# A change to a kernel

A Trainium2 kernel in Tile. Each change is traced through the code before it is run; then its result is given, and at the end why.

## The inputs

From the reference program:

~~~python
D_MODEL = 1024
BATCH = 1
SEQ = 256
DEPTH = 2
MEM_LEN = 256
D_FF = 2816
LN_EPS = 1e-5
RMS_EPS = 1e-6
ROPE_THETA = 10000.0
DEEPNORM_ALPHA = (2 * DEPTH) ** 0.25
DEEPNORM_BETA = (8 * DEPTH) ** -0.25
Q_BLOCK = 128
NEG_INF = -1e30
N_BRANCHES = 4
GMLP_CHUNK = 128
GMLP_GROUPS = 4
GMLP_WIDTH = 512
GMLP_GROUP_DIM = GMLP_WIDTH // GMLP_GROUPS
CONV_WIDTH = 512
CONV_K = 3
MLA_HEADS = 8
MLA_Q_RANK = 256
MLA_KV_RANK = 128
MLA_NOPE = 64
MLA_ROPE = 32
MLA_V = 64
NSA_HEADS = 8
NSA_KV_GROUPS = 2
NSA_HPG = NSA_HEADS // NSA_KV_GROUPS
NSA_DIM = 64
NSA_KV_WIDTH = NSA_KV_GROUPS * NSA_DIM
CMP_BLOCK = 32
CMP_STRIDE = 16
SLC_BLOCK = 64
SLC_TOPK = 8
WINDOW = 512
XATTN_HEADS = 4
XATTN_DIM = 128
IN_SPLITS = (GMLP_WIDTH, GMLP_WIDTH,
             CONV_WIDTH, CONV_WIDTH, CONV_WIDTH,
             MLA_Q_RANK, MLA_KV_RANK, MLA_ROPE,
             NSA_HEADS * NSA_DIM) + (NSA_KV_WIDTH,) * 6 + (NSA_HEADS * 3,) + (D_MODEL,) * N_BRANCHES
IN_WIDTH = sum(IN_SPLITS)
def setup_inputs(seed=0):
    out = dict(first_inputs(seed))
    for name, value in second_inputs(seed + 1).items():
        if name != "x":
            out[name + "_2"] = value
    return out
def setup_inputs(seed=0):
    import zlib
    import numpy as np
    out = dict(_drawn_inputs(seed))
    spreads = {}
    factors = {'b_in': 5.232,
     'gmlp_ln_g': 8.0,
     'gmlp_ln_b': 8.0,
     'gmlp_bs': 8.0,
     'mla_qnorm_g': 8.0,
     'mla_kvnorm_g': 8.0,
     'nsa_pe_k': 25.384,
     'nsa_pe_v': 8.0,
     'ple_norm_2': 14.339,
     'gla_gate_bias_2': 3.507,
     'gla_head_norm_2': 3.908,
     'lru_conv_b_2': 3.083,
     'lru_ba_2': 64.0,
     'lru_bx_2': 42.167,
     'hgrn_lb_logits_2': 8.0,
     'hgrn_head_norm_2': 2.842}
    for name, (base, spread) in spreads.items():
        noise = np.random.default_rng([zlib.crc32(name.encode()), seed]).standard_normal(out[name].shape)
        drawn = base * np.exp(spread * noise) if base else spread * noise
        out[name] = __import__('jax').numpy.asarray(drawn.astype(out[name].dtype))
    for name, factor in factors.items():
        out[name] = (out[name] * factor).astype(out[name].dtype)
    return out
~~~

## The kernel

This version passes the check below. Parts that the changes do not touch are left out, as marked.

~~~python
from contextlib import ExitStack
import numpy as np
import concourse.bass as bass
import concourse.tile as tile
from concourse import mybir
F32 = mybir.dt.float32
F32R = mybir.dt.float32r
AF = mybir.ActivationFunctionType
ALU = mybir.AluOpType
AX = mybir.AxisListType
PSUM = bass.MemoryType.PSUM
P = 128
D = 1024
S = 256
D_FF = 2816
NEG = -1e30
ALPHA = 4.0 ** 0.25
LN_EPS = 1e-5
RMS_EPS = 1e-6
def _rope(pos, dim):
    inv = np.float32(10000.0) ** (-(np.arange(0, dim, 2, dtype=np.float32) / np.float32(dim)))
    ang = pos.astype(np.float32)[:, None] * inv.astype(np.float32)[None, :]
    c, s = np.cos(ang.astype(np.float64)), np.sin(ang.astype(np.float64))
    return np.concatenate([c, c], 1).astype(np.float32), np.concatenate([-s, s], 1).astype(np.float32)
def constants():
    pos = np.arange(S)
    c64, s64 = _rope(pos, 64)
    c32, s32 = _rope(pos, 32)
    rope = np.concatenate([c64, s64, c32, s32], 1)
    rope = np.ascontiguousarray(rope.reshape(2, P, 192).transpose(1, 0, 2))
    end = np.arange(15) * 16 + 31
    cc, cs = _rope(end, 64)
    crope = np.zeros((32, 256), np.float32)
    crope[:, 128:] = np.tile(np.eye(32), (1, 4))
    for g in range(2):
        crope[g * 16:g * 16 + 15, :64] = cc
        crope[g * 16:g * 16 + 15, 64:128] = cs
    i = np.arange(P)
    causal = np.zeros((P, 256), np.float32)
    causal[:, 128:] = np.where(i[None, :] <= i[:, None], 0.0, NEG)
    valid = np.zeros((P, 2, 32), np.float32)
    cmask = np.full((P, 2, 4, 32), NEG, np.float32)
    for t in range(2):
        v = end[None, :] <= (t * P + i)[:, None]
        for g in range(2):
            valid[:, t, g * 16:g * 16 + 15] = v
            for h in range(2):
                cmask[:, t, g * 2 + h, g * 16:g * 16 + 15] = np.where(v, 0.0, NEG)
    same = (i[:, None] // 64) == (i[None, :] // 64)
    tri = (same & (i[:, None] > i[None, :])).astype(np.float32)
    ind = (i[:, None] // 64 == np.arange(2)[None, :]).astype(np.float32)
    tril_t = (i[:, None] <= i[None, :]).astype(np.float32)
    return {
        "c_ident": np.eye(P, dtype=np.float32),
        "c_rope": rope,
        "c_crope": crope,
        "c_causal": causal,
        "c_valid": valid,
        "c_cmask": cmask.reshape(P, 2, 128),
        "c_tri": np.concatenate([tri, ind], 1),
        "c_tril": tril_t,
    }
def run_all(gen):
    for _ in gen:
        pass
def chain(*gens):
    for g in gens:
        yield from g
def weave(main, side, ratio):
    acc = 0.0
    for _ in main:
        acc += ratio
        while acc >= 1.0:
            acc -= 1.0
            next(side, None)
class Core:
    def __init__(self, tc, ctx, a):
        self.tc, self.a = tc, a
        nc = self.nc = tc.nc
        self.V, self.A, self.G, self.T = nc.vector, nc.scalar, nc.gpsimd, nc.tensor
        e = ctx.enter_context
        self.cst = e(tc.tile_pool(name="cst", bufs=1))
        self.wraw = e(tc.tile_pool(name="wraw", bufs=4))
        self.wsp = e(tc.tile_pool(name="wsp", bufs=8))
        self.xp = e(tc.tile_pool(name="xp", bufs=1))
        self.rp = e(tc.tile_pool(name="rp", bufs=2))
        self.gbp = e(tc.tile_pool(name="gbp", bufs=1))
        self.sc2 = e(tc.tile_pool(name="sc2", bufs=6))
        self.sc4 = e(tc.tile_pool(name="sc4", bufs=2))
        self.bp = e(tc.tile_pool(name="bp", bufs=11))
        self.biasp = e(tc.tile_pool(name="biasp", bufs=2))
        self.smp = e(tc.tile_pool(name="smp", bufs=5))
        self.accp = e(tc.tile_pool(name="accp", bufs=4, space=PSUM))
        self.atp = e(tc.tile_pool(name="atp", bufs=2, space=PSUM))
        self.tpp = e(tc.tile_pool(name="tpp", bufs=2, space=PSUM))
        self.ident = self.const("c_ident")
        self.mhalf = self.cst.tile([P, 32], F32, name="mhalf")
        self.V.memset(self.mhalf, -0.5)
        self.one = self.cst.tile([P, 1], F32, name="one")
        self.V.memset(self.one, 1.0)
    def const(self, name):
        src = self.a[name]
        t = self.cst.tile(list(src.shape), F32, tag=name, name=name)
        self.nc.sync.dma_start(out=t, in_=src)
        return t
    def bank(self, name="acc", n=512):
        return self.accp.tile([P, n], F32, tag="acc", name=name)
    def at(self, name="at"):
        return self.atp.tile([P, 512], F32, tag="at", name=name)
    def tp(self):
        return self.tpp.tile([P, 4, P], F32, tag="tp", name="tp")
    def blk(self, shape, dt=F32, name="blk"):
        return self.bp.tile(shape, dt, tag="blk", name=name)
    def s2(self, shape=None, name="s2"):
        return self.sc2.tile(shape or [P, 512], F32, tag="s2", name=name)
    def s4(self, shape=None, name="s4"):
        return self.sc4.tile(shape or [P, D], F32, tag="s4", name=name)
    def sm(self, n, name="sm"):
        return self.smp.tile([P, n], F32, tag="sm%d" % n, name=name)
    def new_x(self, t, name="x"):
        return self.rp.tile([P, D], F32, tag="x%d" % t, name="%s%d" % (name, t))
    def new_xT(self):
        return self.xp.tile([P, 8, 2, S], F32R, tag="xT", name="xT")
    def row_bcast(self, row, tag):
        n = row.shape[-1]
        g = self.gbp.tile([P, n], F32, tag=tag, name=tag)
        self.load_bcast(g, row)
        return g
    def load_bcast(self, dst, row):
        n = row.shape[-1]
        self.nc.sync.dma_start(out=dst, in_=row.rearrange("(o n) -> o n", o=1).broadcast_to([P, n]))
    def slot(self, parts, n):
        raw = self.wraw.tile([P, 1024], F32, tag="raw", name="raw")
        hi = self.wsp.tile([P, 1024], F32R, tag="whi", name="whi")
        lo = self.wsp.tile([P, 1024], F32R, tag="wlo", name="wlo")
        for view, src in parts(raw):
            self.nc.sync.dma_start(out=view, in_=src)
        m = n // 2
        for v in (slice(0, m), slice(m, n)):
            self.A.copy(hi[:, v], raw[:, v])
            self.V.tensor_sub(lo[:, v], raw[:, v], hi[:, v].bitcast(F32))
        return hi, lo
    def slot_kn(self, wv, k0, nk, c0, n):
        def parts(raw):
            yield raw[:, :nk * n].rearrange("p (k n) -> p k n", n=n), wv[:, k0:k0 + nk, c0:c0 + n]
        hi, lo = self.slot(parts, nk * n)
        r = lambda x: x[:, :nk * n].rearrange("p (k n) -> p k n", n=n)
        return r(hi), r(lo)
    def mm3(self, ps, xh, xl, wh, wl, start, stop):
        mm = self.T.matmul
        mm(ps, xh, wh, start=start, stop=False)
        mm(ps, xh, wl, start=False, stop=False)
        return mm(ps, xl, wh, start=False, stop=stop)
    def lin(self, X, nk, wv, c0, n, evac, order=(0, 1), kper=2):
        ps = [None, None]
        for t in order:
            ps[t] = self.bank("lin")
        for k0 in range(0, nk, kper):
            m = min(kper, nk - k0)
            wh, wl = self.slot_kn(wv, k0, m, c0, n)
            for t in order:
                for k in range(m):
                    xh, xl = X(k0 + k, t)
                    self.mm3(ps[t][:, :n], xh, xl, wh[:, k, :], wl[:, k, :], k0 + k == 0, k0 + k == nk - 1)
            yield
        for t in order:
            evac(t, ps[t][:, :n])
        yield
    def linT(self, XT, nk, wv, c0, m, evac):
        ps = self.bank("linT", 256)
        wh, wl = self.slot_kn(wv, 0, nk, c0, m)
        for k in range(nk):
            xh, xl = XT(k)
            mm = self.T.matmul
            mm(ps[:m, :], wh[:, k, :], xh, start=(k == 0), stop=False)
            mm(ps[:m, :], wh[:, k, :], xl, start=False, stop=False)
            mm(ps[:m, :], wl[:, k, :], xh, start=False, stop=(k == nk - 1))
        evac(ps[:m, :])
        yield
    def lin_rows(self, X, ks, wv, done, skew=6, mid=None, last=False):
        o = [[self.bank("o") for _ in range(2)] for _ in range(2)]
        ks = list(ks)
        def unit(w, kk, t, hs=(0, 1)):
            xh, xl = X(kk, t)
            for h in hs:
                sl = slice(h * 512, h * 512 + 512)
                mm = self.mm3(o[t][h], xh, xl, w[0][:, 0, sl], w[1][:, 0, sl], kk == ks[0], kk == ks[-1])
            return mm
        n = len(ks) - skew
        for kk in ks[:n]:
            if mid is not None and kk == ks[n // 2]:
                mid()
            w = self.slot_kn(wv, kk, 1, 0, D)
            for t in range(2):
                unit(w, kk, t)
            yield
        ws = [(self.slot_kn(wv, kk, 1, 0, D), kk) for kk in ks[n:]]
        for h in range(2):
            for w, kk in ws:
                mm = unit(w, kk, 0, (h,))
        yield
        done(0, o[0])
        with self.tc.issue_after(mm.ins):
            for hs in ((0,), (1,)) if last else ((0, 1),):
                for w, kk in ws:
                    unit(w, kk, 1, hs)
        yield
        done(1, o[1])
    def split_to(self, hi, lo, src):
        self.A.copy(hi, src)
        self.V.tensor_sub(lo, src, hi.bitcast(F32))
    def to_T(self, src, dst, nk):
        for b in range(0, nk, 4):
            n = min(4, nk - b)
            tp = self.tp()
            for j in range(n):
                self.T.transpose(tp[:, j, :], src[:, (b + j) * P:(b + j + 1) * P], self.ident)
            self.split_to(dst[:, b:b + n, 0, :], dst[:, b:b + n, 1, :], tp[:, :n, :])
    def rows_T(self, rows, tag):
        tot = sum(r.shape[0] for r in rows)
        ld = self.s2([P, P], name="rowld")
        i = 0
        for r in rows:
            n = r.shape[0]
            self.nc.sync.dma_start(out=ld[i:i + n, :], in_=r)
            i += n
        tp = self.tp()
        self.T.transpose(tp[:, 0, :tot], ld[:tot, :], self.ident[:tot, :tot])
        out = self.gbp.tile([P, tot], F32, tag=tag, name=tag)
        self.A.copy(out, tp[:, 0, :tot])
        return out
    def rsqrt(self, out, var, eps, on_v=False):
        n = out.shape[-1]
        (self.V if on_v else self.G).tensor_scalar_add(out, var, eps)
        self.G.tensor_tensor(out, out, self.mhalf[:, :n], op=ALU.pow)
    def layer_norm(self, t, x, o, c, G, B, xT):
        y = self.s4(name="lny")
        sm = self.sm(2, "sum")
        for h in range(2):
            sl = slice(h * 512, h * 512 + 512)
            self.V.scalar_tensor_tensor(y[:, sl], x[:, sl], ALPHA / c, o[h], op0=ALU.mult, op1=ALU.add,
                                        accum_out=sm[:, h:h + 1])
        mu = self.sm(2, "mu")
        self.V.tensor_add(mu[:, 0:1], sm[:, 0:1], sm[:, 1:2])
        self.V.tensor_scalar_mul(mu[:, 1:2], mu[:, 0:1], -1.0 / D)
        var = self.sm(1, "var")
        junk = self.s4(name="lnj")
        self.A.activation(junk, y, AF.Square, bias=mu[:, 1:2], accum_out=var)
        rs = self.sm(1, "rs")
        self.V.tensor_scalar(rs, var, 1.0 / D, LN_EPS / (c * c), op0=ALU.mult, op1=ALU.add)
        self.G.tensor_tensor(rs, rs, self.mhalf[:, 0:1], op=ALU.pow)
        xn = self.new_x(t)
        for h in range(2):
            sl = slice(h * 512, h * 512 + 512)
            self.V.scalar_tensor_tensor(xn[:, sl], y[:, sl], mu[:, 1:2], G[:, sl], op0=ALU.add, op1=ALU.mult)
            self.V.scalar_tensor_tensor(xn[:, sl], xn[:, sl], rs, B[:, sl], op0=ALU.mult, op1=ALU.add)
            if xT is not None:
                tp = self.tp()
                for j in range(4):
                    self.T.transpose(tp[:, j, :], xn[:, (4 * h + j) * P:(4 * h + j + 1) * P], self.ident)
                self.split_to(xT[:, 4 * h:4 * h + 4, 0, t * P:(t + 1) * P],
                              xT[:, 4 * h:4 * h + 4, 1, t * P:(t + 1) * P], tp)
        return xn
    def mean_sq(self, out, src, n):
        junk = self.s2(name="junk") if n <= 512 else self.s4(name="junk")
        self.A.activation(junk[:, :n], src, AF.Square, scale=float(n) ** -0.5, accum_out=out)
    def rms_prep(self, t, x, gcol, xT, parts=None):
        for h in range(2):
            if parts is not None:
                parts(h)
            tp = self.tp()
            for j in range(4):
                self.T.transpose(tp[:, j, :], x[:, (4 * h + j) * P:(4 * h + j + 1) * P], self.ident)
            for j in range(4):
                k = 4 * h + j
                hi, lo = [xT[:, k, i, t * P:(t + 1) * P] for i in range(2)]
                self.A.mul(hi, tp[:, j, :], gcol[:, k:k + 1])
                self.V.scalar_tensor_tensor(lo, tp[:, j, :], gcol[:, k:k + 1], hi.bitcast(F32),
                                            op0=ALU.mult, op1=ALU.subtract)
        return self.row_scale(t, x)
    def row_scale(self, t, x):
        ss = self.sm(1, "ss")
        self.mean_sq(ss, x, D)
        rs = self.rp.tile([P, 1], F32, tag="rs%d" % t, name="rs%d" % t)
        self.rsqrt(rs, ss, RMS_EPS)
        return rs
    @staticmethod
    def X_of(xT):
        return lambda k, t: (xT[:, k, 0, t * P:(t + 1) * P], xT[:, k, 1, t * P:(t + 1) * P])
    @staticmethod
    def XT_of(xT):
        return lambda k: (xT[:, k, 0, :], xT[:, k, 1, :])
    def ffn(self, xT, w1, w3, w2, done, rs=None, mid=None, pre=()):
        X = self.X_of(xT)
        w1v = w1.rearrange("(k p) c -> p k c", p=P)
        w3v = w3.rearrange("(k p) c -> p k c", p=P)
        gT, pre = [], list(pre)
        def glu(t, h1, h3, n):
            s = self.s2(name="silu")
            if rs is None:
                self.A.activation(s[:, :n], h1, AF.Silu)
                self.V.tensor_mul(s[:, :n], s[:, :n], h3)
            else:
                self.A.activation(s[:, :n], h1, AF.Silu, scale=rs[t])
                self.V.scalar_tensor_tensor(s[:, :n], h3, rs[t], s[:, :n], op0=ALU.mult, op1=ALU.mult)
            return s
        for c in range(5):
            h = [[self.bank("h") for _ in range(2)] for _ in range(2)]
            for i, wv in enumerate((w1v, w3v)):
                for k0 in range(0, 8, 2):
                    wh, wl = pre.pop(0) if pre else self.slot_kn(wv, k0, 2, c * 512, 512)
                    for t in range(2):
                        for k in range(2):
                            xh, xl = X(k0 + k, t)
                            mm = self.mm3(h[t][i], xh, xl, wh[:, k, :], wl[:, k, :], k0 + k == 0, k0 + k == 7)
                    if c and i == 0 and k0 == 0:
                        with self.tc.issue_after(mm.ins):
                            for t in range(2):
                                self.to_T(ss[t], gT[-1][t], 4)
                    yield
            gT.append([self.blk([P, 4, 2, P], F32R, "gT") for _ in range(2)])
            ss = [glu(t, h[t][0], h[t][1], 512) for t in range(2)]
        h = [self.at("ht") for _ in range(2)]
        for k0 in range(0, 8, 2):
            def parts(raw):
                v = raw.rearrange("p (k n) -> p k n", n=512)
                yield v[:, :, 0:256], w1v[:, k0:k0 + 2, 2560:2816]
                yield v[:, :, 256:512], w3v[:, k0:k0 + 2, 2560:2816]
            wh, wl = [w.rearrange("p (k n) -> p k n", n=512) for w in self.slot(parts, 1024)]
            for t in range(2):
                for k in range(2):
                    xh, xl = X(k0 + k, t)
                    mm = self.mm3(h[t], xh, xl, wh[:, k, :], wl[:, k, :], k0 + k == 0, k0 + k == 7)
            if k0 == 0:
                with self.tc.issue_after(mm.ins):
# ... lines 336 to 338 left out
        gl = self.blk([P, 2, 2, 2, P], F32R, "gT")
        gT.append([gl[:, 0], gl[:, 1]])
        for t in range(2):
            self.to_T(glu(t, h[t][:, 0:256], h[t][:, 256:512], 256), gl[:, t], 2)
        def GX(kk, t):
            g = gT[kk // 4][t]
            return g[:, kk % 4, 0, :], g[:, kk % 4, 1, :]
        yield from self.lin_rows(GX, range(22), w2.rearrange("(k p) c -> p k c", p=P), done, mid=mid)
    def rope(self, out, x, cc, ss, nh, d):
        p = x.shape[0]
        hd = d // 2
        ta = self.s4([P, nh, d], name="ropea")[:p]
        tb = self.s4([P, nh, d], name="ropeb")[:p]
        b = lambda v: v.unsqueeze(1).broadcast_to([p, nh, v.shape[-1]])
        self.V.tensor_mul(tb[:, :, 0:hd], x[:, :, hd:d], b(ss[:, 0:hd]))
        self.V.tensor_mul(tb[:, :, hd:d], x[:, :, 0:hd], b(ss[:, hd:d]))
        self.V.tensor_mul(ta, x, b(cc))
        for o, lo, n, rep in out:
            u, v = ta[:, lo:lo + n], tb[:, lo:lo + n]
            if rep:
                u, v = [w.unsqueeze(2).broadcast_to([p, n, rep, d]) for w in (u, v)]
            self.V.tensor_add(o, u, v)
    def attend(self, t, heads, q_of, k_of, v_of, scale, dv, finish):
# ... lines 362 to 364 left out
        mask = self.causal[:, 256 - w:256]
        for h0 in range(0, len(heads), per):
            hs = heads[h0:h0 + per]
            sp = self.at("sp")
# ... lines 369 to 372 left out
            for j in range(per):
                self.V.tensor_tensor_reduce(out=sm[:, j * w:(j + 1) * w], in0=sp[:, j * w:(j + 1) * w], in1=mask,
                                            scale=1.0, scalar=-3.0e38, op0=ALU.add, op1=ALU.max,
                                            accum_out=mx[:, j:j + 1])
            nb = self.sm(8, "nb")
# ... lines 378 to 396 left out
    def mla(self, l, zl, out):
# ... lines 398 to 401 left out
        kpet = self.gbp.tile([P, 2, 32], F32, tag="kpe", name="kpe")
        for t in range(2):
# ... lines 404 to 413 left out
            self.to_T(zn, lt, 3)
            latT.append(lt)
            kp = kpet[:, t]
            self.rope([(kp.unsqueeze(1), 0, 1, 0)], z[:, 384:416].unsqueeze(1),
                      self.ropet[:, t, 128:160], self.ropet[:, t, 160:192], 1, 32)
            kpe.append(kp)
            yield
        qm = [self.blk([P, 8, 96], name="qm") for _ in range(2)]
        uq = a["mla_wuq"][l].rearrange("(k p) c -> p k c", p=P)
        for c in range(2):
            def ev(t, ps):
                self.A.copy(qm[t][:, 4 * c:4 * c + 4, :], ps.rearrange("p (h d) -> p h d", d=96))
# ... lines 426 to 442 left out
            def ev(t, ps):
                v = ps.rearrange("p (h d) -> p h d", d=128)
                self.A.copy(km[t][:, 4 * c:4 * c + 4, 0:64], v[:, :, 0:64])
                self.A.copy(vm[:, t, 4 * c:4 * c + 4, :], v[:, :, 64:128])
# ... lines 447 to 456 left out
        for t in range(2):
            oc = self.s2([P, 8, 64], name="oc")
            def fin(hs, po, rec):
                n = len(hs)
                self.V.tensor_mul(oc[:, hs[0]:hs[0] + n, :], po, rec.unsqueeze(2).broadcast_to([P, n, 64]))
            yield from self.attend(t, list(range(8)), lambda h: qT[h // 4][:96, h % 4, t * P:(t + 1) * P],
# ... lines 463 to 467 left out
    def nsa(self, l, R, KC, VV, gate, out):
# ... lines 469 to 500 left out
        kcT = self.gbp.tile([P, 32], F32, tag="kcT", name="kcT")
        vb = self.gbp.tile([P, 4, 64], F32, tag="vb", name="vb")
        self.G.memset(vb, 0.0)
        for kv in range(2):
# ... lines 505 to 522 left out
            if kv == 0:
# ... lines 524 to 528 left out
                self.A.copy(kcT, tp[:, 0, :32])
            else:
                ps = self.at("vrep")
                self.T.matmul(ps[:, 0:64], self.crope[:, 128:256], kc, start=True, stop=True)
# ... lines 533 to 537 left out
        for t in range(2):
# ... lines 539 to 541 left out
            for r in range(2):
# ... lines 543 to 546 left out
                self.V.scalar_tensor_tensor(sf[:, r * P:(r + 1) * P], sp[:, 0:P], 0.125, self.cmask[:, t, :],
                                            op0=ALU.mult, op1=ALU.add)
            mx = self.sm(8, "mx")
            self.V.tensor_reduce(mx, s, axis=AX.X, op=ALU.max)
            self.V.tensor_sub(s, s, mx.unsqueeze(2).broadcast_to([P, 8, 32]))
            self.A.activation(sf, sf, AF.Exp)
            den = self.sm(8, "den")
            self.V.tensor_reduce(den, s, axis=AX.X, op=ALU.add)
            self.V.tensor_mul(s, s, self.valid[:, t, :].unsqueeze(1).broadcast_to([P, 8, 32]))
            tp = self.tp()
# ... lines 557 to 573 left out
        for t in range(2):
            for br in range(2):
                def fin(hs, po, rec):
                    self.V.tensor_mul(rec, rec, gate[t][:, hs[0]:hs[-1] + 1:2, 1 + br])
                    for j, h in enumerate(hs):
                        o = oc[t][:, h, :]
                        self.V.scalar_tensor_tensor(o, po[:, j, :], rec[:, j:j + 1], o, op0=ALU.mult, op1=ALU.add)
                def half(h):
                    return slice((h % 2) * 64, (h % 2) * 64 + 64)
                yield from self.attend(t, [0, 2, 4, 6, 1, 3, 5, 7], lambda h: qT[half(h), h // 2, t * P:(t + 1) * P],
                                       lambda h: kT[half(h), 2 * br + h // 4, :],
                                       lambda h, k: VV[k][:, br, h // 4, :], 0.125, 64, fin)
            res.append(self.blk([P, 4, 2, P], F32R, "resd"))
            self.to_T(oc[t].rearrange("p h d -> p (h d)"), res[t], 4)
            yield
        out["d"] = res
    def gmlp(self, l, u, v, res):
        a = self.a
        gb = self.s4([P, 2, 512], name="gm_gb")
        G, B = gb[:, 0], gb[:, 1]
# ... lines 594 to 604 left out
        for t in range(2):
# ... lines 606 to 611 left out
            self.V.scalar_tensor_tensor(v[t], v[t], mv[:, 0:1], G, op0=ALU.subtract, op1=ALU.mult)
            self.V.scalar_tensor_tensor(v[t], v[t], rs, B, op0=ALU.mult, op1=ALU.add)
            sp = self.at("gm")
            for g in range(4):
                self.T.matmul(sp[:, g * P:(g + 1) * P], wT[:, g, :], v[t][:, g * P:(g + 1) * P], start=True, stop=True)
            for g in range(4):
                gs = slice(g * P, (g + 1) * P)
                self.V.scalar_tensor_tensor(u[t][:, gs], sp[:, gs], bs[:, g:g + 1], u[t][:, gs],
                                            op0=ALU.add, op1=ALU.mult)
            yield
            self.to_T(u[t], res[t], 4)
            yield
    def mixing_prep(self, l):
        a = self.a
        if l == 0:
            for nm in ("rope", "crope", "causal", "valid", "cmask", "tri", "tril"):
                setattr(self, nm + "t" if nm == "rope" else nm, self.const("c_" + nm))
        rows = lambda v: v.rearrange("(n p) -> n p", p=P)
        self.cvec = self.rows_T([rows(a["b_in"][l][1024:2560]), rows(a["conv_w"][l].rearrange("k c -> (k c)"))], "cvec")
        self.peT = self.rows_T([a["nsa_pe_k"][l].rearrange("(m r) d -> m (r d)", r=2),
                                a["nsa_pe_v"][l].rearrange("(m r) d -> m (r d)", r=2)], "peT")
        self.gbs = self.rows_T([a["gmlp_bs"][l]], "gm_bs")
    def mixing(self, l, xT, done):
# ... lines 635 to 637 left out
        X, XT = self.X_of(xT), self.XT_of(xT)
        def bias(c0, n):
            b = self.biasp.tile([P, 512], F32, tag="bias", name="bias")
            self.load_bcast(b[:, :n], b_in[c0:c0 + n])
            return b
        def plain(c0, n, dst, order=(0, 1)):
            b = bias(c0, n)
            return self.lin(X, 8, wv, c0, n, lambda t, ps: self.V.tensor_add(dst[t], ps, b[:, :n]), order)
# ... lines 646 to 650 left out
        R = [self.blk([P, 12, 64], name="R") for _ in range(2)]
        KCt = self.blk([P, 2, 4, 2, 64], name="KC")
        KC = [KCt[:, 0], KCt[:, 1]]
        VVt = self.gbp.tile([P, 2, 2, 2, 64], F32, tag="VV", name="VV")
        VV = [VVt[:, 0], VVt[:, 1]]
        gatet = self.gbp.tile([P, 2, 8, 3], F32, tag="gate", name="gate")
        gate = [gatet[:, 0], gatet[:, 1]]
        side = chain(self.mla(l, zl, res), self.nsa(l, R, KC, VV, gate, res))
        def main():
            yield from plain(2976, 512, [R[t][:, 0:8, :].rearrange("p h d -> p (h d)") for t in range(2)])
            b1 = bias(3488, 512)
            def ev1(t, ps):
                f = lambda v, n: v.rearrange("p (g d) -> p g d", d=64).unsqueeze(2).broadcast_to([P, 4, n, 64])
                self.V.tensor_add(KC[t], f(ps[:, 0:256], 2), f(b1[:, 0:256], 2))
                self.V.tensor_add(R[t][:, 8:10, :].rearrange("p h d -> p (h d)"), ps[:, 256:384], b1[:, 256:384])
                self.V.tensor_add(VV[t][:, 0].rearrange("p h d -> p (h d)"), ps[:, 384:512], b1[:, 384:512])
            yield from self.lin(X, 8, wv, 3488, 512, ev1)
            b2 = bias(4000, 280)
            def ev2(t, ps):
                self.V.tensor_add(R[t][:, 10:12, :].rearrange("p h d -> p (h d)"), ps[:, 0:128], b2[:, 0:128])
                self.V.tensor_add(VV[t][:, 1].rearrange("p h d -> p (h d)"), ps[:, 128:256], b2[:, 128:256])
                g = gate[t].rearrange("p h c -> p (h c)")
                self.V.tensor_add(g, ps[:, 256:280], b2[:, 256:280])
                self.A.activation(g, g, AF.Tanh, scale=0.5)
                self.V.tensor_scalar(g, g, 1.0, 0.5, op0=ALU.add, op1=ALU.mult)
            yield from self.lin(X, 8, wv, 4000, 280, ev2)
        weave(main(), side, 0.5)
        resb = []
        def conv():
            for j in range(4):
                zc = {}
                def ev(nm):
                    def f(ps):
# ... lines 684 to 686 left out
                        elif nm == "h":
                            z = zc["z"] = self.s2([P, 258], name="cz")
                            self.G.memset(z[:, 0:2], 0.0)
                            self.V.scalar_tensor_tensor(z[:, 2:258], ps, cvec[:, 8 + j:9 + j], zc["c"],
                                                        op0=ALU.add, op1=ALU.mult)
                            y = zc["y"] = self.s2([P, S], name="cy")
                            self.V.tensor_scalar_mul(y, z[:, 0:256], cvec[:, 12 + j:13 + j])
                            for k in (1, 2):
                                self.V.scalar_tensor_tensor(y, z[:, k:k + 256], cvec[:, 12 + 4 * k + j:13 + 4 * k + j],
                                                            y, op0=ALU.mult, op1=ALU.add)
                        else:
                            y = zc["y"]
                            self.V.scalar_tensor_tensor(y, ps, cvec[:, j:j + 1], y, op0=ALU.add, op1=ALU.mult)
                            if j % 2 == 0:
                                resb.append(self.blk([P, 2, 2, S], F32R, "resb"))
                            r = resb[j // 2]
                            self.split_to(r[:, j % 2, 0, :], r[:, j % 2, 1, :], y)
# ... lines 704 to 708 left out
        def gates(i, h, th):
            c0 = 4280 + i * D + h * 512
            b = bias(c0, 512)
            def ev(t, ps):
                self.V.tensor_add(th[t], ps, b)
                self.A.activation(th[t], th[t], AF.Tanh, scale=0.5)
            return self.lin(X, 8, wv, c0, 512, ev)
        def branch(i, h, th, RX, wout):
            sl = slice(h * 512, h * 512 + 512)
            def ev(t, ps):
                if i == 1:
                    self.V.scalar_tensor_tensor(merged[t][:, sl], th[t], 1.0, ps, op0=ALU.add, op1=ALU.mult)
                else:
                    self.V.scalar_tensor_tensor(th[t], th[t], 1.0, ps, op0=ALU.add, op1=ALU.mult)
                    self.G.tensor_add(merged[t][:, sl], merged[t][:, sl], th[t])
            return self.lin(RX, 4, a[wout][l].rearrange("(k p) c -> p k c", p=P), h * 512, 512, ev)
# ... lines 725 to 728 left out
        def gated(i, RX, wo):
            for h in range(2):
                th = [self.s2(name="th") for _ in range(2)]
                yield from gates(i, h, th)
                yield from branch(i, h, th, RX, wo)
# ... lines 734 to 751 left out
        def merge(t, o):
            for h in range(2):
                sl = slice(h * 512, h * 512 + 512)
                self.V.scalar_tensor_tensor(thd[t][:, sl], thd[t][:, sl], 1.0, o[h], op0=ALU.add, op1=ALU.mult)
                self.V.tensor_add(merged[t][:, sl], merged[t][:, sl], thd[t][:, sl])
                tp = self.tp()
                for j in range(4):
                    self.T.transpose(tp[:, j, :], merged[t][:, (4 * h + j) * P:(4 * h + j + 1) * P], self.ident)
                self.split_to(mT[:, 4 * h:4 * h + 4, 0, t * P:(t + 1) * P],
                              mT[:, 4 * h:4 * h + 4, 1, t * P:(t + 1) * P], tp)
# ... lines 762 to 780 left out
    def mem_K(self, l, memT):
        kT = self.kx = self.blk([P, 4, S], name="xkT")
        kv = self.a["xattn_wk"][l].rearrange("(k p) c -> p k c", p=P)
        for h in range(4):
            yield from self.linT(lambda k: (memT[k // 2][:, k % 2, 0, :], memT[k // 2][:, k % 2, 1, :]), 8, kv, h * P, P,
                                 lambda ps: self.A.copy(kT[:, h, :], ps))
    def xattn(self, l, xT, memT, done):
# ... lines 788 to 790 left out
        M = lambda k, t: (memT[k // 2][:, k % 2, 0, t * P:(t + 1) * P], memT[k // 2][:, k % 2, 1, t * P:(t + 1) * P])
        vw = a["xattn_wv"][l].rearrange("(k p) c -> p k c", p=P)
        def mem_V(h):
            return self.lin(M, 8, vw, h * 256, 256, lambda t, ps: self.A.copy(vx[:, t, h * 256:h * 256 + 256], ps),
                            kper=4)
        run_all(mem_V(0))
        qT = self.blk([P, 4, S], name="xqT")
        def evq(t, ps):
            q = self.s2(name="xq")
            self.A.copy(q, ps)
            tp = self.tp()
            for h in range(4):
                self.T.transpose(tp[:, h, :], q[:, h * P:(h + 1) * P], self.ident)
            self.A.copy(qT[:, :, t * P:(t + 1) * P], tp)
# ... lines 805 to 808 left out
        def soft(t, g):
# ... lines 810 to 817 left out
            den = self.sm(2, "den2")
            pr = self.s2([P, 2, S], name="xp")
            for j in range(2):
                self.A.activation(pr[:, j, :], sp[:, j * S:(j + 1) * S], AF.Exp, bias=nb[:, j:j + 1], scale=scale,
# ... lines 822 to 832 left out
        def weigh(t, g):
            pT = pTs[t, g]
            po = self.at("xpo")
            for j in range(2):
                h = 2 * g + j
                for k in range(2):
                    self.T.matmul(po[:, j * P:(j + 1) * P], vx[:, k, h * P:(h + 1) * P], pT[:, 2 * j + k, :],
                                  start=(k == 0), stop=(k == 1))
            self.split_to(oT[t][:, 2 * g:2 * g + 2, 0, :], oT[t][:, 2 * g:2 * g + 2, 1, :],
                          po[:, 0:256].rearrange("p (h n) -> p h n", n=P))
# ... lines 843 to 850 left out
        OX = lambda k, t: (oT[t][:, k, 0, :], oT[t][:, k, 1, :])
        run_all(self.lin_rows(OX, range(4), a["xattn_wo"][l].rearrange("(k p) c -> p k c", p=P), done, skew=4))
    def neg_abs(self, out, x):
        self.V.scalar_tensor_tensor(out, x, -1.0, x, op0=ALU.mult, op1=ALU.min)
    def log1p_exp(self, out, x):
        self.A.activation(out, x, AF.Exp)
        self.A.activation(out, out, AF.Ln, bias=self.one)
    def mix0_prep(self):
# ... lines 859 to 863 left out
        na, e, w, w2, pl = [self.gbp.tile([P, 4], F32, tag="lt%d" % i, name="lt") for i in range(5)]
        l8 = self.gbp.tile([P, 4], F32, tag="l8", name="l8")
# ... lines 866 to 876 left out
        self.V.tensor_scalar_mul(pl, pl, -2.0)
        self.V.scalar_tensor_tensor(pl, lam, 0.0, pl, op0=ALU.min, op1=ALU.add)
        self.V.tensor_scalar_mul(l8, pl, 8.0)
        bdt = self.blk([P, 2, 4, P], name="bd")
# ... lines 881 to 886 left out
        gup = self.gbp.tile([32, 256], F32, tag="gup", name="gup")
# ... lines 888 to 890 left out
        lrT = self.gbp.tile([32, S], F32, tag="lrT", name="lrT")
        self.V.memset(lrT, 1.0)
        self.m0 = vec, l8, bd, gup, hn, lrT
    def mix0(self, xT, rs, done):
        a = self.a
        wv = a["m0_w_in_2"][0].rearrange("(k p) c -> p k c", p=P)
        X, XT = self.X_of(xT), self.XT_of(xT)
# ... lines 898 to 901 left out
        def evq(t, ps):
            self.A.mul(q[t], ps, rs[t])
        def evv(t, ps):
            self.A.mul(vv[t], ps, rs[t])
        run_all(self.lin(X, 8, wv, 0, 512, evq))
        rsb = self.gbp.tile([P, S], F32, tag="rsb", name="rsb")
# ... lines 908 to 919 left out
        def lru_in():
            for j in range(4):
                def ev(ps):
# ... lines 923 to 927 left out
                    for k in (1, 2, 3):
                        self.V.scalar_tensor_tensor(y, xpad[:, k:k + 256], vec[:, 4 * k + j:4 * k + j + 1], y,
                                                    op0=ALU.mult, op1=ALU.add)
                    self.V.tensor_scalar_add(y, y, vec[:, 16 + j:17 + j])
                    pa = self.at("pa")
                    for i in range(2):
                        self.T.matmul(pa[:, i * S:(i + 1) * S], bd[i][:, j, :], y, start=True, stop=True)
                    self.A.activation(rg[:, j, :], pa[:, 0:S], AF.Sigmoid, bias=vec[:, 20 + j:21 + j])
                    sig.append(self.A.activation(ig[:, j, :], pa[:, S:2 * S], AF.Sigmoid, bias=vec[:, 24 + j:25 + j]))
                yield from self.linT(XT, 8, wv, 1552 + j * P, P, ev)
        qT = self.s4([P, 2, S], name="gqT")
        gd = self.gbp.tile([P, 2, 4], F32, tag="gd", name="gd")
# ... lines 940 to 968 left out
        def lru():
# ... lines 970 to 980 left out
            for j in range(4):
                self.V.tensor_mul(ig[:, j, :], ig[:, j, :], xc[:, j, :])
                self.V.tensor_scalar(dn[:, j, :], th[:, j, :], -1.0, 1.0, op0=ALU.mult, op1=ALU.add)
                self.V.reciprocal(dn[:, j, :], dn[:, j, :])
                self.V.tensor_mul(th[:, j, :], th[:, j, :], dn[:, j, :])
                yield
            self.A.activation(th, th, AF.Sqrt, scale=-2.0)
            for j in range(4):
                self.V.tensor_mul(ig[:, j, :], ig[:, j, :], th[:, j, :])
                self.V.tensor_tensor_scan(xc[:, j, :], rg[:, j, :], ig[:, j, :], 0.0, op0=ALU.mult, op1=ALU.add)
                yield
        side = lru()
        weave(self.lin(X, 8, wv, 512, 512, evv), side, 1.5)
        run_all(side)
        def lru_gate():
            for j in range(4):
                def ev(ps):
                    g = self.s2([P, S], name="lg")
                    self.V.tensor_mul(g, ps, rsb)
                    self.A.activation(g, g, AF.Gelu_apprx_tanh)
                    if j % 2 == 0:
                        resx.append(self.blk([P, 2, 2, S], F32R, "resx"))
                    r = resx[j // 2]
                    self.V.tensor_mul(xc[:, j, :], xc[:, j, :], g)
                    self.split_to(r[:, j % 2, 0, :], r[:, j % 2, 1, :], xc[:, j, :])
                yield from self.linT(XT, 8, wv, 2064 + j * P, P, ev)
        def evg(t, ps):
            self.A.activation(sgf[t], ps, AF.Silu, scale=rs[t])
        def gla():
# ... lines 1010 to 1012 left out
            for t in range(2):
                po = self.at("gpo")
                for c in range(2):
# ... lines 1016 to 1021 left out
                    for r in range(2):
# ... lines 1023 to 1026 left out
                        for i in range(2):
                            self.V.scalar_tensor_tensor(ns[hr, i, r, :], st[hr, i, r, :],
                                                        gd[hr, i, 2 * t + c:2 * t + c + 1],
                                                        kv[hr, i * 256 + r * P:i * 256 + r * P + P],
                                                        op0=ALU.mult, op1=ALU.add)
                    for i in range(2):
                        self.T.matmul(po[rw, i * 256:i * 256 + 256], qT[:, i, t * P + c * 64:t * P + c * 64 + 64],
                                      ns[:, i].rearrange("p r d -> p (r d)"), start=True, stop=True)
                    yield
                reso.append(self.blk([P, 4, 2, P], F32R, "reso"))
                self.head_out(po, sg[t], hn, reso[t])
                yield
# ... lines 1039 to 1041 left out
        def OX(k, t):
            if k < 4:
                return reso[t][:, k, 0, :], reso[t][:, k, 1, :]
            r = resx[(k - 4) // 2]
            return r[:, k % 2, 0, t * P:(t + 1) * P], r[:, k % 2, 1, t * P:(t + 1) * P]
        run_all(self.lin_rows(OX, (4, 5, 6, 7, 0, 1, 2, 3), a["m0_w_out_2"][0].rearrange("(k p) c -> p k c", p=P), done,
                              skew=4))
    def head_out(self, po, sg, hn, dst):
# ... lines 1050 to 1059 left out
        for h in range(4):
            self.T.transpose(tp[:, h, :], oc[:, h, :], self.ident)
        hi, lo = dst[:, :, 0, :], dst[:, :, 1, :]
        self.A.mul(hi, tp, hn)
        self.V.scalar_tensor_tensor(lo, tp, hn, hi.bitcast(F32), op0=ALU.mult, op1=ALU.subtract)
    def mix1_prep(self):
        a = self.a
# ... lines 1067 to 1075 left out
        self.log1p_exp(lp, lp)
        self.V.scalar_tensor_tensor(lp, d, 0.0, lp, op0=ALU.max, op1=ALU.add)
        self.A.activation(om, d, AF.Sigmoid, scale=-1.0)
        self.m1 = hn, d, om, lp
    def mix1(self, xT, rs, done):
        a = self.a
        wv = a["m1_w_in_2"][0].rearrange("(k p) c -> p k c", p=P)
        X = self.X_of(xT)
# ... lines 1084 to 1088 left out
        for t in range(2):
            n = self.gbp.tile([P, 1], F32, tag="nrs%d" % t, name="nrs")
            self.V.tensor_scalar_mul(n, rs[t], -1.0)
            nrs.append(n)
        def evf(h):
            sl = slice(h * 512, h * 512 + 512)
            def f(t, ps):
                self.A.mul(zf[t][:, sl], ps, rs[t])
                self.A.activation(w[t][:, sl], ps, AF.Abs, scale=rs[t])
                self.A.activation(kk[t][:, sl], ps, AF.Sigmoid, scale=nrs[t])
                self.V.tensor_mul(kk[t][:, sl], kk[t][:, sl], om[:, sl])
            return f
        run_all(chain(self.lin(X, 8, wv, 1024, 512, evf(0)), self.lin(X, 8, wv, 1536, 512, evf(1))))
        gd = self.gbp.tile([P, 8, 4], F32, tag="hgd", name="hgd")
        last = []
        lf = [self.blk([P, D], name="hlf") for _ in range(2)]
        def logf():
            def log1p_exp2():
                for fn in (dict(func=AF.Exp, scale=-1.0), dict(func=AF.Ln, bias=self.one)):
                    for t in range(2):
                        self.A.activation(w[t], w[t], **fn)
                    yield
# ... lines 1111 to 1130 left out
            for t in range(2):
                for h in range(8):
                    self.T.matmul(pg[:, 4 * h + 2 * t:4 * h + 2 * t + 2], lf[t][:, h * P:(h + 1) * P],
                                  self.tri[:, P:P + 2], start=True, stop=True)
            last.append(self.A.activation(gd, pg[:, 0:32].rearrange("p (h c) -> p h c", c=4), AF.Exp))
            yield
        vv = [self.new_x(t, "hv") for t in range(2)]
        sts = []
        def states():
            for t in range(2):
                for c in range(2):
                    rw = slice(c * 64, c * 64 + 64)
                    ns = self.blk([P, 8, P], name="hst")
                    for hh in range(2):
# ... lines 1145 to 1149 left out
                        if not sts:
                            self.A.copy(ns[:, 4 * hh:4 * hh + 4, :], kv.rearrange("p (i d) -> p i d", d=P))
                        else:
                            for j in range(4):
                                h = 4 * hh + j
                                self.V.scalar_tensor_tensor(ns[:, h, :], sts[-1][:, h, :],
                                                            gd[:, h, 2 * t + c:2 * t + c + 1],
                                                            kv[:, j * P:(j + 1) * P], op0=ALU.mult, op1=ALU.add)
                        yield
                    sts.append(ns)
        side = chain(logf(), states())
        weave(chain(*[self.lin(X, 8, wv, 2048 + h * 512, 512,
# ... lines 1162 to 1164 left out
        def evg(h):
            def f(t, ps):
                self.A.mul(sg[t][:, 4 * h:4 * h + 4, :], ps.rearrange("p (h d) -> p h d", d=P), rs[t])
            return f
        weave(chain(self.lin(X, 8, wv, 3072, 512, evg(0)), self.lin(X, 8, wv, 3584, 512, evg(1))), side, 0.8)
        qT = [self.blk([P, 4, S], name="hqT") for _ in range(2)]
        def evq(h):
            def f(t, ps):
                s = self.s2(name="hq")
                with self.tc.issue_after(last[0].ins):
                    self.A.activation(s, ps, AF.Silu, scale=rs[t])
                tp = self.tp()
                for j in range(4):
                    self.T.transpose(tp[:, j, :], s[:, j * P:(j + 1) * P], self.ident)
                self.A.copy(qT[h][:, :, t * P:(t + 1) * P], tp)
            return f
        outs = {}
        def heads(t, hh):
            po = self.at("hpo")
            for c in range(2):
                for j in range(4):
                    self.T.matmul(po[c * 64:c * 64 + 64, j * P:(j + 1) * P],
                                  qT[hh][:, j, t * P + c * 64:t * P + c * 64 + 64], sts[2 * t + c][:, 4 * hh + j, :],
                                  start=True, stop=True)
            outs[t, hh] = self.blk([P, 4, 2, P], F32R, "hoT")
            self.head_out(po, sg[t][:, 4 * hh:4 * hh + 4, :], hn, outs[t, hh])
            yield
# ... lines 1192 to 1198 left out
        OX = lambda k, t: (outs[t, k // 4][:, k % 4, 0, :], outs[t, k // 4][:, k % 4, 1, :])
        run_all(self.lin_rows(OX, range(8), a["m1_w_out_2"][0].rearrange("(k p) c -> p k c", p=P), done, skew=4))
    def ple_prep(self, l):
        a = self.a
        pT = self.pT = self.blk([P, 2, 2, S], F32R, "pT")
        for t in range(2):
            pr = self.s2([P, 256], name="prow")
            self.nc.sync.dma_start(out=pr, in_=a["p_2"][l, 0, t * P:(t + 1) * P, :])
            self.to_T(pr, pT[:, :, :, t * P:(t + 1) * P], 2)
    def ple_p(self, l):
        a, pT = self.a, self.pT
        pp = [self.blk([P, D], name="pp") for _ in range(2)]
        wv = a["ple_proj_2"][l].rearrange("(k p) c -> p k c", p=P)
        for h in range(2):
            yield from self.lin(self.X_of(pT), 2, wv, h * 512, 512,
                                lambda t, ps: self.A.copy(pp[t][:, h * 512:h * 512 + 512], ps))
        self.pp = pp
def body(tc, a):
    with ExitStack() as ctx:
        k = Core(tc, ctx, a)
        nc = tc.nc
        x = [None, None]
# ... lines 1221 to 1236 left out
        def ln_step(g, b, c, norm=None):
            G = k.row_bcast(g, "G")
            B = k.row_bcast(b, "B")
            gcol = k.rows_T([rows(norm)], "gcol") if norm is not None else None
            st = {}
            def done(t, o):
                if t == 0:
                    st["T"] = k.new_xT()
                x[t] = k.layer_norm(t, x[t], o, c, G, B, st["T"] if norm is None else None)
                if norm is not None:
                    rs[t] = k.rms_prep(t, x[t], gcol, st["T"])
            return st, done
        def rms_step(g, c):
            gcol = k.rows_T([rows(g)], "gcol")
            st = {}
            def done(t, o):
                if t == 0:
                    st["T"] = k.new_xT()
                xn = k.new_x(t)
                def part(h):
                    sl = slice(h * 512, h * 512 + 512)
                    k.V.scalar_tensor_tensor(xn[:, sl], o[h], c, x[t][:, sl], op0=ALU.mult, op1=ALU.add)
                rs[t] = k.rms_prep(t, xn, gcol, st["T"], part)
                x[t] = xn
            return st, done
        def ple_step(norm):
            gcol = k.rows_T([rows(norm)], "gcol") if norm is not None else None
            G = k.row_bcast(a["final_norm_2"], "G") if norm is None else None
            st = {}
            def done(t, o):
# ... lines 1267 to 1270 left out
                def part(h):
                    sl = slice(h * 512, h * 512 + 512)
                    k.A.activation(s[:, sl], o[h], AF.Sigmoid, scale=rs[t])
                    k.V.tensor_mul(s[:, sl], s[:, sl], k.pp[t][:, sl])
                    k.V.tensor_add(xn[:, sl], x[t][:, sl], s[:, sl])
                if norm is not None:
                    rs[t] = k.rms_prep(t, xn, gcol, st["T"], part)
                else:
                    ss = k.sm(2, "fss")
                    for h in range(2):
# ... lines 1281 to 1283 left out
                    k.V.tensor_add(r, ss[:, 0:1], ss[:, 1:2])
                    k.V.tensor_scalar(r, r, 0.5, RMS_EPS, op0=ALU.mult, op1=ALU.add)
                    k.G.tensor_tensor(r, r, k.mhalf[:, 0:1], op=ALU.pow)
                    for h in range(2):
# ... lines 1288 to 1292 left out
        for l in range(2):
# ... lines 1294 to 1303 left out
            xT = st["T"]
            st, done = ln_step(a["ln4_g"][l], a["ln4_b"][l], 0.5, a["ffn_norm_2"][0, 0] if l == 1 else None)
            run_all(k.ffn(xT, a["ffn2_w1"][l], a["ffn2_w3"][l], a["ffn2_w2"][l], done))
            xT = st["T"]
        for l in range(2):
            st, done = rms_step(a["mix_norm_2"][l], 0.5)
            run_all(k.ffn(xT, a["ffn_w1_2"][l, 0], a["ffn_w3_2"][l, 0], a["ffn_w2_2"][l, 0], done, list(rs),
                          mid=k.mix0_prep if l == 0 else k.mix1_prep))
            xT = st["T"]
            st, done = rms_step(a["ffn_norm_2"][l, 1], 1.0)
            (k.mix0 if l == 0 else k.mix1)(xT, list(rs), done)
            xT = st["T"]
            st, done = rms_step(a["ple_norm_2"][l], 0.5)
# ... lines 1317 to 1319 left out
            run_all(k.ple_p(l))
            st, done = ple_step(a["ffn_norm_2"][1, 0] if l == 0 else None)
            run_all(k.lin_rows(k.X_of(xT), range(8), a["ple_gate_2"][l].rearrange("(k p) c -> p k c", p=P), done,
                               skew=6, last=(l == 1)))
            xT = st.get("T")
_INS = [
# ... lines 1326 to 1334 left out
def kernel(**inputs):
# ... lines 1336 to 1343 left out
    for name, v in arrays.items():
        aps[name[3:]] = nc.dram_tensor(name, v.shape, mybir.dt.from_np(v.dtype), kind="ExternalInput").ap()
    aps["out"] = nc.dram_tensor("out_0", (1, S, D), F32, kind="ExternalOutput").ap()
# ... lines 1347 to 1351 left out
~~~

## The check

Each version is built for the chip and then run in the instruction-level simulator with its race detector on. The run must end, and the outputs must be finite and agree with the reference within bounds. A version can fail by a data race, a semaphore race, a deadlock, NaN or inf, wrong values, a read of memory that it has not written, or a refusal by the build. The simulator fills memory that was never written with NaN and refuses most reads of bytes that still belong to an earlier tile. Tile gives a tile its slot at its first write; tiles of one tag take their slots in the order in which the code first writes them, while other ready work may be reordered; a deadlock over slots is found when the kernel is built. The race detector takes semaphore waits and drains, with what follows from them, as order. Queue order serves between TensorE's matmuls and transposes, except in the row-tile case below; on another engine it does not order a compute instruction's write after an earlier compute instruction's read, whatever the distance. It also counts as data races, when nothing orders them, two engines on one PSUM bank and 32-partition quadrant, reads included; two matmuls from different row tiles of one tiling mode into one bank and quadrant; and two Pool instructions in which different Q7 cores both read or both write the same 16 partitions, the cores being counted from each operand's start partition. A wait on an engine's compute instruction covers its earlier compute instructions. Most reads of SBUF or PSUM bytes last written under another tensor's name are refused, padding included.

## Change 1, to the kernel above

~~~diff
--- before.py
+++ after.py
@@ -14,6 +14,7 @@
 S = 256
 D_FF = 2816
 NEG = -1e30
+HOMES_0, HOMES_1, HOMES_2 = "bwwwb", "wbwbbbb", "bwbwbwb"
 ALPHA = 4.0 ** 0.25
 LN_EPS = 1e-5
 RMS_EPS = 1e-6
@@ -73,6 +74,15 @@
         while acc >= 1.0:
             acc -= 1.0
             next(side, None)
+class Ring:
+    def __init__(self, tag):
+        self.tag, self.pools, self.i = tag, [], 0
+    def add(self, tc, ctx):
+        self.pools.append(ctx.enter_context(tc.tile_pool(name="%s%d" % (self.tag, len(self.pools)), bufs=1)))
+    def tile(self, shape, dt, name):
+        k = self.i % len(self.pools)
+        self.i += 1
+        return self.pools[k].tile(shape, dt, tag="%s%d" % (self.tag, k), name=name)
 class Core:
     def __init__(self, tc, ctx, a):
         self.tc, self.a = tc, a
@@ -80,14 +90,20 @@
         self.V, self.A, self.G, self.T = nc.vector, nc.scalar, nc.gpsimd, nc.tensor
         e = ctx.enter_context
         self.cst = e(tc.tile_pool(name="cst", bufs=1))
+        self.whi, self.wlo, self.bp = Ring("whi"), Ring("wlo"), Ring("blk")
+        def place(homes):
+            for r in homes:
+                for q in (self.whi, self.wlo) if r == "w" else (self.bp,):
+                    q.add(tc, ctx)
+        place(HOMES_0)
+        self.xp = e(tc.tile_pool(name="xp", bufs=1))
+        place(HOMES_1)
         self.wraw = e(tc.tile_pool(name="wraw", bufs=4))
-        self.wsp = e(tc.tile_pool(name="wsp", bufs=8))
-        self.xp = e(tc.tile_pool(name="xp", bufs=1))
         self.rp = e(tc.tile_pool(name="rp", bufs=2))
         self.gbp = e(tc.tile_pool(name="gbp", bufs=1))
         self.sc2 = e(tc.tile_pool(name="sc2", bufs=6))
         self.sc4 = e(tc.tile_pool(name="sc4", bufs=2))
-        self.bp = e(tc.tile_pool(name="bp", bufs=11))
+        place(HOMES_2)
         self.biasp = e(tc.tile_pool(name="biasp", bufs=2))
         self.smp = e(tc.tile_pool(name="smp", bufs=5))
         self.accp = e(tc.tile_pool(name="accp", bufs=4, space=PSUM))
@@ -110,7 +126,7 @@
     def tp(self):
         return self.tpp.tile([P, 4, P], F32, tag="tp", name="tp")
     def blk(self, shape, dt=F32, name="blk"):
-        return self.bp.tile(shape, dt, tag="blk", name=name)
+        return self.bp.tile(shape, dt, name)
     def s2(self, shape=None, name="s2"):
         return self.sc2.tile(shape or [P, 512], F32, tag="s2", name=name)
     def s4(self, shape=None, name="s4"):
@@ -131,8 +147,8 @@
         self.nc.sync.dma_start(out=dst, in_=row.rearrange("(o n) -> o n", o=1).broadcast_to([P, n]))
     def slot(self, parts, n):
         raw = self.wraw.tile([P, 1024], F32, tag="raw", name="raw")
-        hi = self.wsp.tile([P, 1024], F32R, tag="whi", name="whi")
-        lo = self.wsp.tile([P, 1024], F32R, tag="wlo", name="wlo")
+        hi = self.whi.tile([P, 1024], F32R, "whi")
+        lo = self.wlo.tile([P, 1024], F32R, "wlo")
         for view, src in parts(raw):
             self.nc.sync.dma_start(out=view, in_=src)
         m = n // 2
~~~

### Trace

1. The diff, hunk by hunk.
   - Constants: three strings, HOMES_0 "bwwwb", HOMES_1 "wbwbbbb", HOMES_2 "bwbwbwb".
   - `Ring`: a list of pools with `bufs=1`, a counter `i`, and `tile()`, which picks pool `i % len`.
   - `Core.__init__`: `wsp` (8 slots each of `whi` and `wlo`) and `bp` (11 slots of `blk`) become Rings; `xp` moves earlier. SBUF pools only; the PSUM pools are unchanged.
   - `blk`: calls `self.bp.tile(shape, dt, name)`.
   - `slot`: calls `self.whi.tile` and `self.wlo.tile`. Shapes stay [P, 1024] F32R.

2. Counts. HOMES_0 gives b 2, w 3. HOMES_1 gives b 5, w 2. HOMES_2 gives b 4, w 3. Totals are b = 11 and w = 8, the same as `bufs=11` and `bufs=8`. Each "w" adds one `whi` and one `wlo` pool. All pools are entered before the first `tile()` call, so `len` is constant at 11 and 8.

3. Names and space. Tags are `blk0`..`blk10`, `whi0`..`whi7` and `wlo0`..`wlo7`, each in its own pool. The largest printed blk shape is 4096 bytes per partition (`[P, 4, 2, P]`, `[P, 2, 2, S]`, `[P, D]`), and each single slot is sized to the largest tile that lands in it, so the total does not grow. `self.wsp` and the old `tag="blk"` calls have no printed user left. Argument order `(shape, dt, name)` matches all three callers.

4. Does an operand become illegal for its engine? Tiles keep shape, dtype and partition start 0; only their byte offsets change. No instruction is added, and Tile still tracks every access. This place closes.

5. What does the ring change in slot choice? Before, a new tile could take any of 11 slots that was free at its first write. Now tile number n goes to slot n mod 11, and its first write must wait for the release of tile n − 11, whatever else is free. The question is whether tile n − 11 is ever read only after work that needs tile n.

6. Weights. In `lin`, `w` from `slot_kn` is used up before the `yield`, so a woven side generator cannot hold it. In `lin_rows` with skew 6, `ws` holds the last 6; t = 0 reads all 6, then t = 1 reads all 6. A following allocation takes the two slots after those, then the slot of `ws[0]`, whose readers are earlier in code order. In `ffn`, `pre.pop(0)` consumes in order of creation. For these printed uses tile n − 8 has its last read before tile n is needed.

7. `ffn`. Trips c = 0..4 make two `gT` tiles each, 10 in all, and `gl` is the eleventh. With base b they take slots b..b+10, one each. `lin_rows` reads `gT[0]` at kk 0..3 and `gT[1]` at kk 4..7. With n = 16, `mid()` comes before kk = 8; `bdt` in `mix0_prep` is tile b+11, in the slot of `gT[0][0]`, last read at kk = 3. It closes here. At the tail, `gT[4][1]` is read last; the next users first take older slots. `ffn` is in rotation order.

8. `mixing`, where lifetimes are mixed. Printed allocations: `R = [self.blk([P, 12, 64], name="R") for _ in range(2)]`, then `KCt = self.blk(...)`. Call them tiles r, r+1, r+2. The side generator is `chain(self.mla(...), self.nsa(l, R, KC, VV, gate, res))`. `nsa` is the consumer handed R and KC; `mla` is not handed them. So in code order R and KC are still to be read when `mla` ends.

9. How many blk tiles does `mla` take? Printed: `qm = [self.blk([P, 8, 96], name="qm") ...]`, two. Used in printed lines, with creation left out: `lt` twice (`latT.append(lt)`), `qT[h // 4]` (two tiles indexed `[:96, h % 4, ...]` over 256 columns, 4096 bytes each), `km[t]` (two, with 8 heads and at least 64 columns written per head) and `vm[:, t, ...]` (2 × 8 × 64 × 4 = 4096 bytes); likely also a key transpose for `attend` and the output for `out`. The pools of these are not printed. `sc2` tiles of 2048 bytes are too small for `qT` or `vm`, and `sc4` has two slots, which `rope` takes in turn through `ropea` and `ropeb`. The blk pool is the fitting home for most.

10. Hand run under that reading, if no other blk tile is taken in between: R0 r, R1 r+1, KC r+2, `lt` r+3 and r+4, `qm` r+5 and r+6, `qT` r+7 and r+8, `km` r+9 and r+10, `vm` r+11. By that numbering the slot of `vm` is the slot of R0. Writing `vm` would then wait for the release of R0. The release waits for R0's readers in `nsa`.

11. Can `nsa` run first? It is traced after `mla` and allocates blk tiles from the same counter, such as `resd`; some of their numbers lie 11 after tiles of `mla`. Some of those cannot be released until the `attend` loop in `mla` has read `vm`. More directly, instructions on one engine for `nsa` sit after those of `mla`, and reordering ready work is the only escape. Going on early from R to `nsa`'s transposes would need a blk destination whose number is past r+11, likely in a slot held by KC or by a `mla` tile that itself waits for `vm`. The cycle likely closes: `vm` waits for R, R waits for `nsa`, and `nsa` waits behind `mla`.

12. Does the earlier code avoid it? With 11 interchangeable slots, `lt`, `qm` and `km` free up as `mla` advances, and `vm` and the rest take those while R and KC remain. The live count at any time can stay within 11 although the number of allocations across R's life exceeds 11. The ring removes exactly this freedom.

13. Other spans. `mix0`: `bd` is used in `lru_in`, after allocations that are partly left out. `mix1`: the four `hst` tiles, `hqT` two and `hoT` four stay within 11 from the first `hst`. `xattn`: `kx` is made in `mem_K` and read in `soft`; the count between them is left out. These are not decided.

14. Weighing. Counts, space, operands and the weight rings close. The blk ring, with R and KC still to be read after `mla`, should produce a circular wait over slots, found when the kernel is built. The doubt lies in the left-out allocation lines of `mla`. The forecast is a deadlock.

Verdict before the run: it deadlocks (chance of passing: 14 in 100).

### Result

The version deadlocked.

~~~text
DeadlockException: Deadlock detected!
Tile vb_10814 (needed by I-10815, InstMemset from kernel.py::519) is waiting for a slot of tag 'vb' (without tag= or offset=, a tile's tag is its name) of pool 'gbp' (bufs=1); all of that tag's slots are held by vb_3623.
Tile G_5363 (needed by I-5364, InstDMACopy from kernel.py::147) is waiting for a slot of tag 'G' (without tag= or offset=, a tile's tag is its name) of pool 'gbp' (bufs=1); all of that tag's slots are held by G_1791.
Tile B_5365 (needed by I-5366, InstDMACopy from kernel.py::147) is waiting for a slot of tag 'B' (without tag= or offset=, a tile's tag is its name) of pool 'gbp' (bufs=1); all of that tag's slots are held by B_1793.
Tile bias_3272 (needed by I-3273, InstDMACopy from kernel.py::147) is waiting for a slot of tag 'bias' (without tag= or offset=, a tile's tag is its name) of pool 'biasp' (bufs=2); all of that tag's slots are held by bias_2807, bias_3029.
Tile ropeb_3494 (needed by I-3495, InstTensorTensor from kernel.py::369) is waiting for a slot of tag 's4' of pool 'sc4' (bufs=2); all of that tag's slots are held by ropea_3450, ropeb_3451.
Tile vm_2449 (needed by I-2545, InstTensorCopy from kernel.py::462) is waiting for a slot of tag 'blk2' of pool 'blk2' (bufs=1); all of that tag's slots are held by R_1883.
Tile whi_2946 (needed by I-2949, InstTensorCopy from kernel.py::156) is waiting for a slot of tag 'whi6' of pool 'whi6' (bufs=1); all of that tag's slots are held by whi_2641.
Tile linT_2639 (needed by I-2648, InstMatmult from kernel.py::191) is waiting for a slot of tag 'acc' of pool 'accp' (bufs=4); all of that tag's slots are held by lin_2452, lin_2453, lin_2623, lin_2624.
Tile whi_2999 (needed by I-3002, InstTensorCopy from kernel.py::156) is waiting for a slot of tag 'whi7' of pool 'whi7' (bufs=1); all of that tag's slots are held by whi_2678.
[cut]
~~~

## Trying a fix

Steps 10 to 12 found this: `vm_2449` waits for `blk2`, whose single slot `R_1883` holds for `nsa`. The shown waits for `linT_2639` and the weights likely follow; the message is cut. A repair needs eleven interchangeable `blk` slots; the FIFO-like weight rings can stay.

~~~diff
--- before.py
+++ after.py
@@ -15,5 +15,5 @@
 D_FF = 2816
 NEG = -1e30
-HOMES_0, HOMES_1, HOMES_2 = "bwwwb", "wbwbbbb", "bwbwbwb"
+HOMES_0, HOMES_1, HOMES_2 = "www", "ww", "www"
 ALPHA = 4.0 ** 0.25
 LN_EPS = 1e-5
@@ -91,8 +91,8 @@
         e = ctx.enter_context
         self.cst = e(tc.tile_pool(name="cst", bufs=1))
-        self.whi, self.wlo, self.bp = Ring("whi"), Ring("wlo"), Ring("blk")
+        self.whi, self.wlo = Ring("whi"), Ring("wlo")
         def place(homes):
             for r in homes:
-                for q in (self.whi, self.wlo) if r == "w" else (self.bp,):
+                for q in (self.whi, self.wlo):
                     q.add(tc, ctx)
         place(HOMES_0)
@@ -105,4 +105,5 @@
         self.sc4 = e(tc.tile_pool(name="sc4", bufs=2))
         place(HOMES_2)
+        self.bp = e(tc.tile_pool(name="bp", bufs=11))
         self.biasp = e(tc.tile_pool(name="biasp", bufs=2))
         self.smp = e(tc.tile_pool(name="smp", bufs=5))
@@ -127,5 +128,5 @@
         return self.tpp.tile([P, 4, P], F32, tag="tp", name="tp")
     def blk(self, shape, dt=F32, name="blk"):
-        return self.bp.tile(shape, dt, name)
+        return self.bp.tile(shape, dt, tag="blk", name=name)
     def s2(self, shape=None, name="s2"):
         return self.sc2.tile(shape or [P, 512], F32, tag="s2", name=name)
~~~

`vm` can again take any free `blk` slot while `R` and `KC` stay held, as in the passing kernel. The counts stay at 11 `blk`, 8 `whi` and 8 `wlo`, so the space total does not grow. The remaining risk is a weight ring: a left-out weave or prefetch could hold an older weight past eight later allocations. The printed uses consume weights in order, and `lin_rows` with skew 6 leaves two slots beside its six, so a pass is likely. Chance of passing: 87 in 100.

The patched version passed the check.

The run confirms that one pool of 11 `blk` slots beside the kept `whi` and `wlo` rings passes; it was not run on a chip. That the weight waits follow from `vm` was inferred from a cut list. "A repair needs eleven interchangeable `blk` slots" is too strong: eleven suffice, and no smaller number was tried. The patch cures the fault without added order, but gives up the separate homes of `blk`.

## Why change 1 failed

The rule comes from the code and the stated Tile behaviour: without `offset=`, a tile takes only a slot of its own tag. With `bufs=1` and `k = self.i % len(self.pools)`, each `blk` tile therefore waits for the tile eleven allocations earlier, even when another slot is free. Before the change all eleven slots had one tag, so a tile released inside `mla` could make room while `R` stayed held for `nsa`.

On a chip. The build stops while the instructions are being ordered, so no program exists and nothing reaches a chip.

The trace in hindsight. Steps 8, 10 and 12 decided it.

Step 7 is false in "`gT[4][1]` is read last": `GX` takes `gT[kk // 4]`, so kk 20 and 21 read `gT[5]`, which is `gl`, and those reads come last. `gl` is also the last of the eleven tiles, so the rotation order found there stands.

Step 11 is incomplete in "in a slot held by KC or by a `mla` tile": by the trace's own numbering r+12 is R1's slot and r+13 is KC's. R1 is also held for `nsa`, so the finding stands.

Step 6 leaves out that `lin_rows` yields between the reads of t = 0 and those of t = 1. With skew 6, a generator woven in there has two weight slots before it meets one still to be read. No printed line weaves `lin_rows`, and the patched version keeps the weight rings and passes.

Steps 9 and 10 rested on left-out allocation lines, and the message does not say which `R` it names, so the count of eight tiles before `vm` stays a guess. Step 11's claim that `nsa` waits on `mla` slots is not printed either. The patched version settles that the `blk` ring was at fault, not how each link of the cycle ran. The spans that step 13 leaves undecided stay open for a `blk` ring, which the patched version no longer has.

To carry over. When a shared multi-slot tag is split into one-slot tags used in rotation, check each long-lived tile: if as many further allocations as there are slots fall before its last reader, the tile that lands on its slot must not be needed by work for which that reader has to wait.
